# A change to a kernel

A Trainium2 kernel in raw Bass. Each change is traced through the code before it is run; then its result is given, and at the end why.

## The inputs

From the reference program:

~~~python
D_MODEL = 1024
BATCH = 1
SEQ = 512
DEPTH = 2
N_MIXERS = 2
N_GDN_LAYERS = (DEPTH + N_MIXERS - 1) // N_MIXERS
N_MLA_LAYERS = DEPTH // N_MIXERS
GDN_HEADS = 8
GDN_HEAD_DIM = 128
GDN_KEY_DIM = GDN_HEADS * GDN_HEAD_DIM
GDN_VALUE_DIM = GDN_HEADS * GDN_HEAD_DIM
GDN_CONV = 4
GDN_CHUNK = 64
GDN_IN = 2 * GDN_KEY_DIM + 2 * GDN_VALUE_DIM + 2 * GDN_HEADS
MLA_HEADS = 8
MLA_NOPE = 128
MLA_ROPE = 64
MLA_V = 128
MLA_Q_RANK = 384
MLA_KV_RANK = 256
MLA_IN = MLA_Q_RANK + MLA_KV_RANK + MLA_ROPE
ROPE_THETA = 10000.0
Q_BLOCK = 128
D_FF = ((8 * D_MODEL + 3 * 256 - 1) // (3 * 256)) * 256
N_MOD = 6
EPS = 1e-6
CHUNK = 64
MEM_LEN = 256
NEG_INF = -1e30
A_Q_HEADS = 8
A_KV_HEADS = 2
A_HEAD_DIM = 64
A_WINDOW = 128
A_WIN_CHUNKS = A_WINDOW // CHUNK
A_WIDTH = A_Q_HEADS * A_HEAD_DIM
B_HEADS = 4
B_KEY_DIM = 128
B_VAL_DIM = 128
B_WIDTH = B_HEADS * B_VAL_DIM
ROT_BASE = 10000.0
C_WIDTH = D_MODEL
C_CONV = 3
X_HEADS = 4
X_HEAD_DIM = D_MODEL // X_HEADS
ODD_IN = 4 * C_WIDTH
def setup_inputs(seed=0):
    out = dict(first_inputs(seed))
    for name, value in second_inputs(seed + 1).items():
        if name != "x":
            out[name + "_2"] = value
    return out
def setup_inputs(seed=0):
    import zlib
    import numpy as np
    out = dict(_drawn_inputs(seed))
    spreads = {}
    factors = {'gdn_norm_g': 3.212,
     'mla_q_norm_g': 8.0,
     'mla_kv_norm_g': 6.393,
     'e_norm_2': 5.453,
     'e_sink_2': 64.0,
     'o_norm_2': 17.451,
     'o_conv_b_2': 64.0,
     'c_norm_2': 8.0,
     'c_mem_norm_2': 8.0,
     'final_norm_2': 29.912}
    for name, (base, spread) in spreads.items():
        noise = np.random.default_rng([zlib.crc32(name.encode()), seed]).standard_normal(out[name].shape)
        drawn = base * np.exp(spread * noise) if base else spread * noise
        out[name] = __import__('jax').numpy.asarray(drawn.astype(out[name].dtype))
    for name, factor in factors.items():
        out[name] = (out[name] * factor).astype(out[name].dtype)
    return out
~~~

## The kernel

This version passes the check below. Parts that the changes do not touch are left out, as marked.

~~~python
from contextlib import ExitStack, contextmanager
import numpy as np
import concourse.bass as bass
from concourse import mybir
ALU = mybir.AluOpType
ACT = mybir.ActivationFunctionType
AX_X = mybir.AxisListType.X
F32 = mybir.dt.float32
F32R = mybir.dt.float32r
I32 = mybir.dt.int32
P = 128
T = 512
TT = T // P
# ... lines 14 to 24 left out
HALF = 64
TABLES = ["ident", "ones", "upto", "decay_neg", "strict", "causal_neg", "band_neg0", "band_neg1"]
HALF_TABLES = ["ident64"] + [f"level{n}" for n in range(6)]
def tables():
    i = np.arange(P)
    row, col = i[:, None], i[None, :]
# ... lines 31 to 40 left out
    row, col = i[:, None] % HALF, i[None, 0:HALF]
# ... lines 42 to 87 left out
VEC_ROWS = P + sum(n for _, n in VEC_B)
TWO_PI = 2 * np.pi
ADA_ROWS = 2
ADA_HEAD = 8
ADA_LAYER = 6 * D // (ADA_ROWS * P)
# ... lines 93 to 96 left out
class Own:
    def __init__(self, eng, sem):
        self.eng, self.sem, self.base, self.off, self.n = eng, sem, 0, 0, 0
    def __call__(self, ins):
        ins.then_inc(self.sem, 1)
# ... lines 102 to 108 left out
    def each(self, i, per, count, start=0):
# ... lines 110 to 115 left out
def build(nc, a, out):
    ctx = ExitStack()
    with ctx:
        def sb(name, shape, dt=F32):
            return ctx.enter_context(nc.sbuf_tensor(name, shape, dt))
        def sem(name):
            return ctx.enter_context(nc.semaphore(name))
# ... lines 123 to 137 left out
        tb = sb("tb", [P, 2, T])
        yt = sb("yt", [P, T])
        vraw, osq, ors, head_out = yt[:], A[:, 11], A[:, 10], A[:, 11]
        tab = sb("tab", [P, len(TABLES) * P + len(HALF_TABLES) * HALF])
        def table(name):
            if name in HALF_TABLES:
                at = len(TABLES) * P + HALF_TABLES.index(name) * HALF
                return tab[:, at:at + HALF]
            n = TABLES.index(name)
            return tab[:, n * P:(n + 1) * P]
        ident, ones = table("ident"), table("ones")
        vec = sb("vec", [P, 2 * P])
        at, col = 0, {}
        for group, base in ((VEC_A, 0), (VEC_B, P)):
            at = base
            for name, n in group:
                col[name] = vec[:, at:at + n]
                at += n
            assert at <= base + P
# ... lines 157 to 162 left out
        cw = sb("cw", [P, 24, 4])
        tok = sb("tok", [P, 5, TT, 8])
        tmp8 = sb("tmp8", [P, 4, TT, 8])
        inv = sb("inv", [P, 2, TT * HALF])
        Xs, XTs, Ps = inv[:, 0], inv[:, 1], A[:, 12, 0:TT * HALF]
        S = sb("S", [P, 2, P])
        mx, nm, esum, rinv = sb("mx", [P, 2]), sb("nm", [P, 2]), sb("esum", [P, 2]), sb("rinv", [P, 2])
        mss = sb("mss", [P, 4])
        emx, enm, esk, ers = (sb(n, [P, 2, 2]) for n in ("emx", "enm", "esk", "ers"))
        chunk_decay = sb("chunk_decay", [P, 8])
        banks = [ctx.enter_context(nc.psum_tensor(f"bank{n}", [P, T], F32)) for n in range(3)]
        B34 = ctx.enter_context(nc.psum_tensor("bank34", [P, 2, T], F32))
        B5, B6, B7 = (ctx.enter_context(nc.psum_tensor(f"bank{n}", [P, T], F32)) for n in (5, 6, 7))
        acc, SS, B3, B4 = banks[:2], banks[2], B34[:, 0], B34[:, 1]
        rstd, tn = B6, (B4, B5)
        late, late2 = A[:, 17], A[:, 16]
        e_q, e_g, e_k, e_v = (A[:, 6], A[:, 0]), (A[:, 7], A[:, 1]), (A[:, 4], A[:, 5]), A[:, 2]
        r_q, r_g, r_k, r_v, r_tok = (A[:, 3], WIDE[:, 0]), (A[:, 15], WIDE[:, 1]), A[:, 12], A[:, 13], A[:, 14]
        r_masked = (cbc[:, 0:T], cbc[:, T:2 * T])
        def e_slab(i, j):
            name = f"e_w{i}" if i >= 0 else "e_a0"
            return SLAB0[name] + j, USE0[name] // 2 + j // 2
        def r_slab(i, j):
            return e_slab(i, j + (2 if i < 3 else 0))
# ... lines 187 to 202 left out
        yt_ready, yh_ready, y_ready = sem("yt_ready"), sem("yh_ready"), sem("y_ready")
# ... lines 204 to 214 left out
        g = {n: sem("g_" + n) for n in (
            "abT", "ab", "gates", "gsum", "conv", "silu", "sq", "ss", "rn", "rows", "kb", "qn", "dec", "erow", "gram", "ktr",
            "vtr", "xt", "x", "xq", "p_ps", "p", "xp", "tok", "v", "wt_ps", "wt", "v_ps", "vn", "s_ps", "s", "o_ps", "osq", "oss",
            "ors", "gs", "qd", "edec", "zab", "azb", "sp", "eb", "gexp")}
        m = {n: sem("m_" + n) for n in (
            "c", "sq", "ss", "rs", "chi", "clo", "part", "q", "ang", "sin", "kvt", "vtok", "g", "mem")}
        block = ctx.enter_context(nc.Block())
        def slab_view(t, kc, cols=P):
            return t[:, 0:kc * cols].rearrange("p (k c) -> p k c", k=kc)
        def own_block(t, tile, b):
            return t[HALF * b:HALF * b + HALF, tile * P + HALF * b:tile * P + HALF * b + HALF]
        def half_block(t, tile, b):
            return t[HALF * b:HALF * b + HALF, tile * HALF:(tile + 1) * HALF]
        def by_cols(w, cols=P):
            return w.rearrange("(k p) (n c) -> n p k c", p=P, c=cols)
        @block.sync
        def _(sp):
            def load(s, src, kc, cols=P):
                if s >= 2:
                    sp.wait_ge(w_split, s - 1)
                sp.dma_start(slab_view(stage[s % 2], kc, cols), src).then_inc(w_loaded[s % 2], 16)
            def load_ada(n):
                if n >= 2:
                    sp.wait_ge(ada_summed, n - 1)
                rows = a["ada_t"][n // ADA_LAYER].rearrange("(n r p) k -> n p r k", p=P, r=ADA_ROWS)
                sp.dma_start(adaw[n % 2], rows[n % ADA_LAYER]).then_inc(ada_loaded[n % 2], 16)
# ... lines 241 to 261 left out
            sp.dma_start(cbc[:], a["c"].broadcast_to((P, D))).then_inc(c_in, 16)
            for n in range(2):
                load_ada(n)
            sp.dma_start(bc8[:, 0, :], a["gdn_a_log"].broadcast_to((P, 8))).then_inc(par_in, 16)
            sp.dma_start(bc8[:, 1, :], a["gdn_dt_bias"].broadcast_to((P, 8))).then_inc(par_in, 16)
            sp.dma_start(bc8[:, 2, :], a["e_sink_2"].broadcast_to((P, 8))).then_inc(par_in, 16)
# ... lines 268 to 333 left out
            rows = out[0].rearrange("(t p) d -> t p d", p=P)
            for t in range(TT):
                sp.wait_ge(scaled_out[t], 1)
                sp.dma_start(rows[t], otok[:, t]).then_inc(out_done, 16)
            sp.wait_ge(out_done, 16 * TT)
        @block.gpsimd
        def _(pool):
            def split(s, n):
# ... lines 342 to 347 left out
                pool.tensor_tensor(low[:, 0:n], raw[:, 0:n], high[:, 0:n].bitcast(F32), ALU.subtract).then_inc(w_split, 1)
# ... lines 349 to 361 left out
        def _(pe):
# ... lines 363 to 366 left out
            def halves(s, kc=KD, cols=P):
                return slab_view(wH[s % WSLOTS], kc, cols), slab_view(wL[s % WSLOTS], kc, cols)
# ... lines 369 to 376 left out
            def slab(s, slot, uses, xh, xl, kc=KD, n=T):
                pe.wait_ge(w_split, s + 1)
                free(slot, uses)
                product(acc[slot], s, xh, xl, kc, n).then_inc(slab_done, 1)
# ... lines 381 to 407 left out
            def turn_over(bank, tiles, width=P):
                for n, tile in enumerate(tiles):
                    mm = pe.transpose(bank[:, n * width:(n + 1) * width], tile, ident)
                return mm
            def norm_squares():
                for k in range(KD):
                    pe.wait_ge(sq_ready, k + 1)
                    pe.matmul(SS[:], ones, sq[:, k % 2, :], start=k == 0, stop=k == KD - 1).then_inc(ss_done, 1)
            def final_squares():
# ... lines 417 to 419 left out
                pe.matmul(B7[:], ones, tb[:, 0, :], start=False, stop=True).then_inc(fss_done, 1)
            def summed_squares(r):
                pe.wait_ge(sq_summed, SUM0[r] + 6)
                pe.matmul(SS[:], ones, sq[:, 1, :], start=True, stop=False).then_inc(ss_done, 1)
                pe.wait_ge(sq_ready, KD * r + KD)
                pe.matmul(SS[:], ones, sq[:, 0, :], start=False, stop=True).then_inc(ss_done, 1)
            def out_turn(k):
# ... lines 427 to 429 left out
                turn_over((B4, B5)[k % 2], [A[:, k, t * P:(t + 1) * P] for t in range(TT)]).then_inc(turned, 1)
# ... lines 431 to 488 left out
            rows = VEC_ROWS - P
            pe.transpose(B3[:, P:VEC_ROWS], A[0:rows, 17, 0:P], ident[0:rows, 0:rows]).then_inc(turned, 1)
            pe.wait_ge(x_in, 16)
            xtok = A[:, 0:8].rearrange("p (t a) c -> p t (a c)", t=TT)
            for k in range(KD):
                if k >= 2:
                    pe.wait_ge(x_ready, k - 1)
                turn_over((B4, B5)[k % 2], [xtok[:, t, k * P:(k + 1) * P] for t in range(TT)]).then_inc(turned, 1)
            norm_squares()
            pe.wait_ge(w_split, 2)
            for k in range(KD):
# ... lines 500 to 502 left out
                pe.matmul(B3[:], h, hL[:, k, :], start=False, stop=False)
                mm = pe.matmul(B3[:], l, hH[:, k, :], start=False, stop=k == KD - 1)
            mm.then_inc(slab_done, 2)
            def gates_of_tokens():
                pe.wait_ge(g["abT"], 1)
                for t in range(TT):
                    mm = pe.transpose(B3[:, 16 * t:16 * t + 16], A[0:16, 12, t * P:(t + 1) * P], ident[0:16, 0:16])
                mm.then_inc(g["ab"], 1)
            def gate_sums():
                pe.wait_ge(g["gates"], 1)
                gflat = tok[:, 4].rearrange("p t h -> p (t h)")
                pe.matmul(B4[:, 0:32], table("upto"), gflat, start=True, stop=True)
                pe.matmul(B4[:, 32:64], ones, gflat, start=True, stop=True).then_inc(g["gsum"], 1)
            q, k_, v, gs0, E, dec, gs1, LT, kdec, XT, ktok, wT, Pm, vn = (A[:, n] for n in range(14))
# ... lines 517 to 521 left out
            def head_squares(i):
                for j, bank in enumerate((B3, B7)):
                    pe.wait_ge(g["sq"], i * 2 + j + 1)
                    pe.matmul(bank[:], ones, sq[:, j, :], start=True, stop=True).then_inc(g["ss"], 1)
            def head_rows(i):
                if i:
                    pe.wait_ge(g["s"], i * 3)
                for t in range(TT):
                    pe.matmul(SS[:, t * P:(t + 1) * P], tok[:, 4, t, i:i + 1].broadcast_to((P, P)), table("upto"), start=True, stop=True)
                for t in range(TT):
                    mm = pe.matmul(B5[:, t * P:(t + 1) * P], tok[:, 1, t, i:i + 1].broadcast_to((P, P)), ident, start=True, stop=True)
                mm.then_inc(g["rows"], 1)
            def head(i, ahead):
# ... lines 535 to 544 stand in the diff
                fill(0, 5)
                pe.wait_ge(g["kb"], i + 1)
                for t in range(TT):
                    c = slice(t * P, (t + 1) * P)
                    mm = pe.matmul(B3[:, c], k_[:, c], Pm[:, c], start=True, stop=True)
                mm.then_inc(g["gram"], 1)
                fill(5, 7)
                pe.wait_ge(g["qn"], i + 1)
                if i:
                    pe.wait_ge(g["ors"], i)
                for t in range(TT):
                    c = slice(t * P, (t + 1) * P)
                    mm = pe.matmul(B4[:, c], k_[:, c], q[:, c], start=True, stop=True)
                mm.then_inc(g["gram"], 1)
# ... lines 559 to 569 stand in the diff
                            pe.wait_ge(yt_ready, i)
# ... lines 571 to 578 stand in the diff
                mm.then_inc(g["p_ps"], 1)
                fill(20, 22)
                pe.wait_ge(g["p"], i * 6 + 6)
                pe.wait_ge(g["xt"], i * 7 + 6)
                for t in range(TT):
                    mm = pe.matmul(half_block(B5, t, 0), half_block(Ps, t, 1), own_block(XT, t, 1), start=True, stop=True)
                mm.then_inc(g["xp"], 1)
# ... lines 586 to 588 left out
                for t in range(TT):
                    c = slice(t * P, (t + 1) * P)
                    mm = pe.matmul(B3[:, c], ktok[:, c], XT[:, c], start=True, stop=True)
# ... lines 592 to 594 left out
                for t in range(TT):
                    c = slice(t * P, (t + 1) * P)
                    mm = pe.matmul(B4[:, c], XT[:, c], v[:, c], start=True, stop=t == 0)
                    if t:
                        pe.wait_ge(g["wt"], i + 1)
                        pe.wait_ge(g["s"], i * 3 + t)
                        mm = pe.matmul(B4[:, c], wT[:, c], S[:, t % 2, :], start=False, stop=True)
                    mm.then_inc(g["v_ps"], 1)
                    if t:
                        pe.matmul(B6[:, c], S[:, t % 2, :], E[:, c], start=True, stop=False)
                    fill(24 + t, 25 + t)
                    pe.wait_ge(g["vn"], i * 4 + t + 1)
                    if t < TT - 1:
                        pe.matmul(B5[:, c], kdec[:, c], vn[:, c], start=True, stop=True).then_inc(g["s_ps"], 1)
                    mm = pe.matmul(B6[:, c], vn[:, c], attn[:, c], start=t == 0, stop=True)
# ... lines 610 to 615 left out
                pe.matmul(B4[:], ones, osq, start=True, stop=True).then_inc(g["oss"], 1)
# ... lines 617 to 638 left out
            def attend(base, units, score, widths, pv, fill=None):
                for u in range(units + 2):
                    if u < units:
                        pe.wait_ge(exp_done, base + u + 1)
                        score(u, (B3, B4)[u % 2]).then_inc(sc_ready, 1)
                    if 1 <= u <= units:
# ... lines 645 to 650 left out
                        turn_over((B5, B6)[w % 2], [Pb[:, t * P:(t + 1) * P] for t in range(widths[w])]).then_inc(tr_ready, 1)
# ... lines 652 to 656 left out
            def latent_q(i, n):
# ... lines 658 to 660 left out
                product(acc[n], SLAB0["mla"] + i * 3, cqH, cqL, 3, cols=256, at=P * n).then_inc(slab_done if n else m["part"], 1)
            def latent_pair(i, ahead):
# ... lines 663 to 665 left out
                product(SS, s0 + 1, cqH, cqL, 3).then_inc(slab_done, 1)
                pe.wait_ge(w_split, s0 + 3)
                for n in range(2):
                    free(n, u0 + 1)
                    product(acc[n], s0 + 2, ckH, ckL, 2, cols=512, at=P * n).then_inc(m["part"], 1)
# ... lines 671 to 715 left out
            turn_over(B7, [A[:, 1, t * P:(t + 1) * P] for t in range(TT)]).then_inc(m["kvt"], 1)
# ... lines 717 to 730 left out
            def window_turn(u):
# ... lines 732 to 736 left out
                turn_over(B5, [Pb[:, hh, b * P:(b + 1) * P] for hh in range(2) for b in range(n)]).then_inc(e_tr, 1)
            def window_values(u):
# ... lines 739 to 741 left out
                if t == 0:
                    pe.wait_ge(m["vtok"], 1)
                    if i:
                        pe.wait_ge(yt_ready, 8 + 2 * i - 1)
                for b in range(n):
                    for hh in range(2):
                        at = (t - n + 1 + b) * P + 64 * (i // 2)
# ... lines 749 to 751 left out
            def ret_turn(j):
# ... lines 753 to 755 left out
                turn_over(SS, [r_v[:, t * P:(t + 1) * P] for t in range(TT)]).then_inc(r_vt, 1)
# ... lines 757 to 764 left out
            def ret_values(j, t):
                if t == 0 and j:
                    pe.wait_ge(yt_ready, 8 + 2 * j)
# ... lines 768 to 770 left out
            def ret_squares(j):
                pe.wait_ge(r_osq, j + 1)
                pe.matmul(SS[:], ones, sq[:, 0, :], start=True, stop=True).then_inc(r_oss, 1)
            def e_window(i):
                cuts = (4, 4, 4) if i < 3 else (3, 3, 2)
                j, at = i - 1, 0
# ... lines 777 to 779 left out
                for t in range(TT):
                    u = i * TT + t
                    window_scores(u)
                    at = fill(cuts[0])
# ... lines 784 to 790 left out
                    at = fill(cuts[1])
# ... lines 792 to 800 left out
                    at = fill(cuts[2])
# ... lines 802 to 901 left out
        def _(act):
# ... lines 903 to 918 left out
            def rstd_of(r, out=rstd[:]):
                inv_sqrt(ss_done, SS0[r + 1], out, SS[:], 1.0 / D).then_inc(rstd_ready, 1)
# ... lines 921 to 950 left out
            def high_y(n, chunk, src=None):
                if src is None:
                    act.wait_ge(yt_ready, n - YT_SKIP[0] + 1)
# ... lines 954 to 956 left out
            def copy_sum(b, s, out, func=ACT.Copy, n=T, wait=slab_done):
# ... lines 958 to 960 left out
                act.activation(out, acc[b][:, 0:n], func).then_inc(taken[b], 1)
# ... lines 962 to 964 left out
            def memory_rows(r):
# ... lines 966 to 973 left out
                for t in range(2):
                    ins = act.activation(mtok[:, t], mtok[:, t], ACT.Copy, scale=mss[:, 2 + t:3 + t])
                ins.then_inc(m["mem"], 1)
# ... lines 977 to 996 left out
            for k in range(KD):
                act.wait_ge(turned, k + 2)
                act.activation(xT[:, k, :], (B4, B5)[k % 2][:], ACT.Copy).then_inc(x_ready, 1)
# ... lines 1000 to 1016 left out
            q, k_, v, gs0, E, dec, gs1, LT, kdec, XT, ktok, wT, Pm, vn = (A[:, n] for n in range(14))
            gs, attn = (gs0, gs1), dec
            pads = A[:, 14:18].rearrange("p a c -> p (a c)")[:, 0:3 * 516].rearrange("p (n c) -> p n c", n=3)
            def head_sum(i, j):
# ... lines 1021 to 1023 left out
                if i:
                    act.wait_ge(*((g["qd"], i), (g["ktr"], i), (g["vtr"], i))[j])
                act.activation(row, acc[b][:], ACT.Copy, scale=cw[:, j * 8 + i, 3:4]).then_inc(taken[b], 1)
# ... lines 1027 to 1033 left out
            def head_rnorms(i):
                for j, (bank, times) in enumerate(((B3, 1.0), (B7, P ** -0.5))):
                    inv_sqrt(g["ss"], i * 2 + j + 1, tb[:, j, :], bank[:], 1.0, times, load=False).then_inc(g["rn"], 1)
            def head_gate(i):
                copy_sum(1, SLAB0["gdn"] + i * 4 + 3, gs[i % 2])
            def head_start(i):
# ... lines 1040 to 1042 left out
                act.activation(E, SS[:], ACT.Exp).then_inc(g["erow"], 1)
            def head_end(i):
                inv_sqrt(g["oss"], i + 1, ors, B4[:], 1.0 / P, load=False).then_inc(g["ors"], 1)
                act.wait_ge(yt_ready, i + 1)
                high_y(i, i, head_out)
            def head(i, ahead):
# ... lines 1049 to 1057 left out
                act.activation(wT, B3[:], ACT.Copy, scale=-1.0).then_inc(g["wt"], 1)
                for t in range(TT):
                    c = slice(t * P, (t + 1) * P)
                    act.wait_ge(g["v_ps"], i * 4 + t + 1)
                    act.activation(vn[:, c], B4[:, c], ACT.Copy).then_inc(g["vn"], 1)
# ... lines 1063 to 1074 left out
                act.activation(osq, B6[:], ACT.Square).then_inc(g["osq"], 1)
# ... lines 1076 to 1097 left out
            act.dma_start(A[:, 11].bitcast(I32), a["positions"].broadcast_to((P, T))).then_inc(wide_in, 16)
            act.dma_start(WIDE[:, 2:8], a["wide"].rearrange("p (a c) -> p a c", c=T)).then_inc(wide_in, 16)
# ... lines 1100 to 1107 left out
            inv_sqrt(m["ss"], 3, tb[:, 0, :], B3[:], 1.0 / 384).then_inc(m["rs"], 1)
            inv_sqrt(m["ss"], 5, tb[:, 1, :], B4[:], 1.0 / 256, load=False).then_inc(m["rs"], 1)
# ... lines 1110 to 1113 left out
            def attend(base, units, scale, widths, pt=None):
                for u in range(units + 1):
# ... lines 1116 to 1121 left out
                    if u >= 1:
# ... lines 1123 to 1125 left out
                        if pt is None:
                            act.wait_ge(pv_done, base + w + 1)
                            act.activation(A[:, PT[w % 2], 0:n], (B5, B6)[w % 2][:, 0:n], ACT.Copy).then_inc(pt_ready, 1)
# ... lines 1129 to 1152 left out
            act.activation(A[:, 2], B7[:], ACT.Copy).then_inc(m["vtok"], 1)
# ... lines 1154 to 1165 left out
            def window_copy(u):
# ... lines 1167 to 1170 left out
                act.activation(A[:, PT[u % 2], 0:n], B5[:, 0:n], ACT.Copy).then_inc(e_pt, 1)
# ... lines 1172 to 1177 left out
            def ret_norm(j):
                act.wait_ge(r_pv, j * 4 + 4)
                act.activation(sq[:, 0, :], B6[:], ACT.Square).then_inc(r_osq, 1)
                inv_sqrt(r_oss, j + 1, tb[:, 1, :], SS[:], 1.0 / P, load=False).then_inc(r_ors, 1)
                high_y(17 + 2 * j, 4 + j)
            def e_window(i):
# ... lines 1184 to 1205 left out
                if i < 4:
                    act.wait_ge(r_vt, i + 1)
                    act.activation(r_tok, SS[:], ACT.Copy).then_inc(r_vtok, 1)
# ... lines 1209 to 1248 left out
            inv_sqrt(ss_done, SS0[9], mss[:, 0:TT], SS[:, 0:TT], 1.0 / D, load=False).then_inc(rstd_ready, 1)
# ... lines 1250 to 1253 left out
        def _(dve):
# ... lines 1255 to 1259 left out
            def tiles(t):
                return t.rearrange("p (t c) -> p t c", c=P)
            def on_tiles(t, width=P):
                return t.unsqueeze(1).broadcast_to((P, TT, width))
            def ada_sum(n, rows=range(ADA_ROWS)):
                if 0 in rows:
                    dve.wait_ge(ada_loaded[n % 2], (n // 2 + 1) * 16)
                for row in rows:
                    at, w = n * ADA_ROWS + row, adaw[n % 2][:, row]
                    ins = dve.tensor_tensor_reduce(out=w, in0=w, in1=cbc[:], scale=1.0, scalar=vec[:, at:at + 1], op0=ALU.mult,
                                                   op1=ALU.add, accum_out=modT[:, at:at + 1])
                if ADA_ROWS - 1 in rows:
                    ins.then_inc(ada_summed, 1)
            def gain_of(n, gain, at):
                dve.wait_ge(ada_summed, (at + 8) // ADA_ROWS)
                own(dve.scalar_tensor_tensor(out=gainA[:, n], in0=modT[:, at:at + 8], scalar=1.0, in1=gain,
                                             op0=ALU.add, op1=ALU.mult))
            def norm(which, gain, shift):
# ... lines 1278 to 1283 left out
                def low(k, j):
                    dve.wait_ge(hh_ready, 8 * n + k + 1)
                    dve.scalar_tensor_tensor(out=hL[:, k, :], in0=tn[j][:], scalar=shift[:, k:k + 1],
                                             in1=hH[:, k, :].bitcast(F32), op0=ALU.add, op1=ALU.subtract).then_inc(h_ready, 1)
# ... lines 1288 to 1297 left out
            def residual(name, gate, r=None, gain=None, norm=None, final=False):
# ... lines 1299 to 1311 left out
                for k in range(KD):
# ... lines 1313 to 1315 left out
                    if gain is not None:
# ... lines 1317 to 1319 left out
                        dve.scalar_tensor_tensor(out=hL[:, k, :], in0=xT[:, k, :], scalar=gain[:, k:k + 1],
                                                 in1=hH[:, k, :].bitcast(F32), op0=ALU.mult, op1=ALU.subtract).then_inc(h_ready, 1)
# ... lines 1322 to 1326 left out
            def low_y(n, chunk, src=None):
                dve.wait_ge(yh_ready, n + 1)
                dve.tensor_tensor(yL[:, chunk, :], yt[:] if src is None else src, yH[:, chunk, :].bitcast(F32),
                                  ALU.subtract).then_inc(y_ready, 1)
                dve.wait_ge(y_ready, n + 1)
            def memory_low(r, n):
                dve.wait_ge(x_memhi, r * 8 + 2 * n + 2)
                for k in range(2):
                    f = 2 * n + k
                    dve.scalar_tensor_tensor(out=memL[:, f], in0=(B3, B7)[n % 2][:, k * MEM:(k + 1) * MEM],
                                             scalar=col[f"cm{r}"][:, f:f + 1], in1=memH[:, f].bitcast(F32),
                                             op0=ALU.mult, op1=ALU.subtract).then_inc(x_memt, 1)
            def ffn(f):
                for part, (k0, n) in enumerate(PARTS):
                    s0, u0 = SLAB0[f"f{f}{part}up"], USE0[f"f{f}{part}up"] // 2
                    for i in range(n):
# ... lines 1343 to 1348 left out
                        dve.tensor_tensor(A[:, 1], acc[1][:], A[:, 0], ALU.mult).then_inc(taken[1], 1)
                        dve.wait_ge(sil_ready, done)
                        dve.tensor_tensor(uL[:, i, :], A[:, 1], uH[:, i, :].bitcast(F32), ALU.subtract).then_inc(u_ready, 1)
# ... lines 1352 to 1361 left out
            dve.tensor_copy(vec[:, 0:VEC_ROWS], B3[:, 0:VEC_ROWS]).then_inc(vec_ready, 1)
# ... lines 1363 to 1371 left out
            dve.tensor_copy(A[0:16, 12], B3[0:16, :]).then_inc(g["abT"], 1)
            dve.wait_ge(par_in, 64)
            dve.wait_ge(g["ab"], 1)
            own(dve.tensor_tensor(tmp8[:, 1], ab[:, :, 0:8], bc8[:, 1, :].unsqueeze(1).broadcast_to((P, TT, 8)), ALU.add))
# ... lines 1376 to 1386 left out
            dve.scalar_tensor_tensor(out=tok[:, 4], in0=tmp8[:, 1], scalar=-1.0,
                                     in1=bc8[:, 0, :].unsqueeze(1).broadcast_to((P, TT, 8)),
                                     op0=ALU.mult, op1=ALU.mult).then_inc(g["gates"], 1)
            dve.wait_ge(g["gexp"], 1)
            own(dve.tensor_copy(tok[:, 0], B4[:, 0:32].rearrange("p (t h) -> p t h", h=8)))
            own.settle()
            dve.tensor_tensor(tok[:, 3], B4[:, 32:64].rearrange("p (t h) -> p t h", h=8), tok[:, 0], ALU.subtract)\
               .then_inc(g["zab"], 2)
            dve.wait_ge(g["gexp"], 2)
            own(dve.tensor_tensor(tok[:, 2], tok[:, 1], tmp8[:, 0], ALU.mult))
            pads = A[:, 14:18].rearrange("p a c -> p (a c)")[:, 0:3 * 516].rearrange("p (n c) -> p n c", n=3)
            own(dve.memset(pads[:, :, 0:3], 0.0))
            own.settle()
            q, k_, v, gs0, E, dec, gs1, LT, kdec, XT, ktok, wT, Pm, vn = (A[:, n] for n in range(14))
            gs, attn = (gs0, gs1), dec
            gl = chunk_decay
            def halves(t):
                return t.rearrange("p (t c) -> p t c", c=HALF)
            own(dve.memset(tiles(XT)[HALF:P, :, 0:HALF], 0.0))
            own.settle()
            def conv(i, j, taps):
                row = (q, k_, vraw)[j]
                if 2 in taps:
                    dve.wait_ge(taken[j % 2], USE0["gdn"] // 2 + i * 2 + j // 2 + 2)
                for tap in taps:
                    own.settle()
                    ins = dve.scalar_tensor_tensor(out=row, in0=pads[:, j, tap:tap + T], scalar=cw[:, j * 8 + i, tap:tap + 1],
                                                   in1=row, op0=ALU.mult, op1=ALU.add)
                    own(ins) if tap else ins.then_inc(g["conv"], 1)
            def head_start(i):
                dve.wait_ge(g["rows"], i + 1)
                for t in range(TT):
                    c = slice(t * P, (t + 1) * P)
                    ins = dve.scalar_tensor_tensor(out=dec[:, c], in0=SS[:, c], scalar=tok[:, 0, t, i:i + 1], in1=table("decay_neg"),
                                                   op0=ALU.subtract, op1=ALU.add)
                ins.then_inc(g["dec"], 1)
# ... lines 1423 to 1425 left out
                dve.tensor_tensor(Pm, B5[:], k_, ALU.mult).then_inc(g["kb"], 1)
                dve.wait_ge(g["rn"], i * 2 + 2)
                dve.tensor_tensor(q, q, tb[:, 1, :], ALU.mult).then_inc(g["qn"], 1)
            def head_end(i):
                dve.wait_ge(g["ors"], i + 1)
                dve.wait_ge(g["gs"], i + 1)
                own(dve.scalar_tensor_tensor(out=vn, in0=B6[:], scalar=col["gdn_norm"], in1=ors, op0=ALU.mult, op1=ALU.mult))
                own.settle()
                dve.tensor_tensor(head_out, vn, gs[i % 2], ALU.mult).then_inc(yt_ready, 1)
            def ada_rows(i):
                for r in range(3 * i, 3 * i + 3):
                    ada_sum(ADA_HEAD + r // 2, (r % 2,))
            def head(i, ahead):
                dve.wait_ge(g["edec"], i + 1)
                dve.wait_ge(g["gram"], i * 2 + 1)
# ... lines 1441 to 1448 stand in the diff
                dve.wait_ge(g["erow"], i + 1)
                own(dve.tensor_copy(gl[:, 0:TT], tiles(E)[:, :, P - 1]))
                if i:
                    head_end(i - 1)
                own.settle()
                dve.wait_ge(g["xp"], i * 7 + 1)
                dve.tensor_copy(Xs, B5[:, 0:TT * HALF]).then_inc(g["x"], 1)
                dve.wait_ge(g["gram"], i * 2 + 2)
                own(dve.tensor_tensor(attn, B4[:], dec, ALU.mult))
                if i:
                    low_y(i - 1, i - 1, head_out)
                dve.wait_ge(g["qn"], i + 1)
                own.settle()
                def kv_scaled(out, bank, n):
                    return dve.tensor_tensor(tiles(out), tiles(bank[:]), per_tile(tok[:, n, :, i]), ALU.mult)
                def between(n):
                    if n == 1:
                        dve.wait_ge(g["ktr"], i + 1)
                        kv_scaled(ktok, B7, 2).then_inc(g["tok"], 1)
                    elif n == 2:
                        dve.tensor_tensor(E, E, q, ALU.mult).then_inc(g["qd"], 1)
                    elif n == 3:
                        dve.wait_ge(g["vtr"], i + 1)
                        kv_scaled(v, B6, 1).then_inc(g["v"], 1)
                    elif n == 4 and ahead:
                        conv(i + 1, 0, (2, 1))
                    elif n == 5 and ahead:
                        conv(i + 1, 1, (2,))
                def below(n):
                    if n == 1:
                        own(kv_scaled(kdec, B7, 3))
                    elif n == 4 and ahead:
                        conv(i + 1, 0, (0,))
                    elif n == 5 and ahead:
                        conv(i + 1, 1, (1,))
                for n in range(1, 6):
                    dve.wait_ge(g["p_ps"], i * 6 + n)
                    dve.tensor_tensor(halves(Ps), halves(B3[:, 0:TT * HALF]), on_tiles(table(f"level{n}"), HALF), ALU.mult)\
                       .then_inc(g["p"], 1)
                    between(n)
                    rows = slice(0, P if n < 5 else HALF)
                    dve.wait_ge(g["x"], i * 6 + n)
                    dve.wait_ge(g["xq"], i * 5 + n)
                    dve.tensor_tensor(Xs[rows], Xs[rows], B4[rows, 0:TT * HALF], ALU.subtract).then_inc(g["x"], 1)
                    dve.wait_ge(g["xt"], i * 7 + n)
                    dve.wait_ge(g["xp"], i * 7 + n + 1)
                    if n < 5:
# ... lines 1496 to 1503 stand in the diff
                dve.wait_ge(g["p_ps"], i * 6 + 6)
                dve.tensor_copy(Ps[HALF:P], B3[HALF:P, 0:TT * HALF]).then_inc(g["p"], 1)
                if ahead:
                    conv(i + 1, 1, (0,))
                dve.wait_ge(g["xp"], i * 7 + 7)
                dve.tensor_scalar(tiles(XT)[0:HALF, :, HALF:P], halves(B5[0:HALF, 0:TT * HALF]), -1.0, None, ALU.mult).then_inc(g["xt"], 1)
                own.settle()
                for t in range(TT - 1):
                    c = slice(t * P, (t + 1) * P)
                    dve.wait_ge(g["s_ps"], i * 3 + t + 1)
                    if t == 0:
                        ins = dve.tensor_copy(S[:, 1, :], B5[:, c])
                    else:
                        dve.wait_ge(g["s"], i * 3 + t)
                        ins = dve.scalar_tensor_tensor(out=S[:, (t + 1) % 2, :], in0=S[:, t % 2, :], scalar=gl[:, t:t + 1],
                                                       in1=B5[:, c], op0=ALU.mult, op1=ALU.add)
                    ins.then_inc(g["s"], 1)
# ... lines 1521 to 1566 left out
            def rotate(out, turned_part, bank, cos, sin, width, done):
                own(dve.tensor_tensor(out, bank[:], cos, ALU.mult))
                for p0 in range(0, P, width):
                    to = p0 + width if p0 // width % 2 == 0 else p0 - width
                    ins = dve.tensor_tensor(turned_part[to:to + width, :], bank[p0:p0 + width, :], sin[p0:p0 + width, :], ALU.mult)
# ... lines 1572 to 1574 left out
            rotate(yt[:], A[:, 17], acc[1], WIDE[:, 0], WIDE[:, 1], 32, lambda ins: ins.then_inc(taken[1], 1))
# ... lines 1576 to 1579 left out
            for j in range(5):
# ... lines 1581 to 1585 left out
                dve.tensor_tensor(hL[:, j, :], A[:, j], hH[:, j, :].bitcast(F32), ALU.subtract).then_inc(m["clo"], 1)
# ... lines 1587 to 1631 left out
            def window_max(u):
# ... lines 1633 to 1635 left out
                first = TABLES.index("band_neg1" if t == 0 else "band_neg0") * P
# ... lines 1637 to 1646 left out
            def window_scale(u):
# ... lines 1648 to 1654 left out
                dve.tensor_tensor(Pb, Pb, ers[:, b].unsqueeze(2).broadcast_to((P, 2, n)), ALU.mult).then_inc(e_pn, 1)
            def window_y(i):
                dve.wait_ge(e_pv, i * TT + TT)
                dve.wait_ge(e_sil, i + 1)
                dve.tensor_tensor(yt[:], B7[:], e_g[i % 2], ALU.mult).then_inc(yt_ready, 1)
            def ret_rotate(i, j):
                s, u = r_slab(i, j)
                dve.wait_ge(slab_done, s + 1)
                rotate((r_q[i % 2], r_k)[j], tb[:, 0, :], acc[j], WIDE[:, 2], WIDE[:, 3], 64, lambda ins: ins.then_inc(taken[j], 1))
# ... lines 1664 to 1669 left out
            def ret_mask(j, t):
# ... lines 1671 to 1674 left out
                dve.tensor_tensor(r_masked[t % 2][:, 0:n], SS[:, 0:n], WIDE[:, 4 + j, 0:n], ALU.mult).then_inc(r_scm, 1)
            def ret_y(j):
# ... lines 1677 to 1680 left out
                dve.tensor_tensor(yt[:], yt[:], r_g[j % 2], ALU.mult).then_inc(yt_ready, 1)
# ... lines 1682 to 1743 left out
            def cross(r):
                def values(s):
                    for c in range(2):
                        dve.wait_ge(slab_done, s + c + 1)
                        dve.tensor_copy(A[:, 4, c * MEM:(c + 1) * MEM], acc[c][:, 0:MEM]).then_inc(taken[c], 1)
# ... lines 1749 to 1754 left out
                def turn(i):
# ... lines 1756 to 1759 left out
                    dve.tensor_copy(A[:, 3], B7[:]).then_inc(x_vtok, 1)
# ... lines 1761 to 1772 left out
            for i in range(0, 8):
# ... lines 1774 to 1778 left out
                dve.tensor_tensor(pads[:, 0, 2:2 + T], acc[0][:], A[:, 1], ALU.mult).then_inc(taken[0], 1)
# ... lines 1780 to 1793 left out
                dve.tensor_tensor(yt[:], A[:, 4], A[:, 2], ALU.mult).then_inc(yt_ready, 1)
# ... lines 1795 to 1851 left out
~~~

## The check

Each version is built for the chip and then run in the instruction-level simulator with its race detector on. The run must end, and the outputs must be finite and agree with the reference within bounds. A version can fail by a data race, a semaphore race, a deadlock, NaN or inf, wrong values, a read of memory that it has not written, or a refusal by the build. The simulator fills memory that was never written with NaN and refuses most reads of bytes that still belong to an earlier tile.

## Change 1, to the kernel above

~~~diff
--- before.py
+++ after.py
@@ -535,10 +535,12 @@
                 def fill(*chunks):
                     if ahead:
                         head_sums(i + 1, range(*chunks))
-                def blocks(bank, lhs, left, rhs, right, bs=(0, 1)):
+                def blocks(bank, lhs, left, rhs, right, take, put, bs=(0, 1)):
                     for t in range(TT):
                         for b in bs:
-                            mm = pe.matmul(half_block(bank, t, b), left(lhs, t, b), right(rhs, t, b), start=True, stop=True)
+                            at = b ^ (t % 2 & take)
+                            mm = pe.matmul(half_block(bank, t, b ^ (t % 2 & put)), left(lhs, t, at), right(rhs, t, at),
+                                           start=True, stop=True)
                     return mm
                 def on_ident(rhs, t, b):
                     return rhs[HALF * b:HALF * b + HALF, HALF * b:HALF * b + HALF]
@@ -559,11 +561,11 @@
                 turn_over(B7, [k_[:, t * P:(t + 1) * P] for t in range(TT)]).then_inc(g["ktr"], 1)
                 fill(7, 8)
                 pe.wait_ge(g["xt"], i * 7 + 1)
-                blocks(B5, XTs, half_block, ident, on_ident).then_inc(g["xp"], 1)
+                blocks(B5, XTs, half_block, ident, on_ident, 1, 0).then_inc(g["xp"], 1)
                 fill(8, 10)
                 for n in range(1, 6):
                     pe.wait_ge(g["x"], i * 6 + n)
-                    blocks(B3, LT, own_block, Xs, half_block).then_inc(g["p_ps"], 1)
+                    blocks(B3, LT, own_block, Xs, half_block, 0, 1).then_inc(g["p_ps"], 1)
                     fill(8 + 2 * n, 10 + 2 * n)
                     if n == 2:
                         if i:
@@ -571,8 +573,8 @@
                         turn_over(B6, [vraw[:, t * P:(t + 1) * P] for t in range(TT)]).then_inc(g["vtr"], 1)
                     pe.wait_ge(g["p"], i * 6 + n)
                     pe.wait_ge(g["xt"], i * 7 + n)
-                    blocks(B4, XTs, half_block, Ps, half_block, (0, 1) if n < 5 else (0,)).then_inc(g["xq"], 1)
-                    blocks(B5, Ps, half_block, XTs, half_block).then_inc(g["xp"], 1)
+                    blocks(B4, XTs, half_block, Ps, half_block, 1, 0, (0, 1) if n < 5 else (0,)).then_inc(g["xq"], 1)
+                    blocks(B5, Ps, half_block, XTs, half_block, 1, 1).then_inc(g["xp"], 1)
                 pe.wait_ge(g["x"], i * 6 + 6)
                 for t in range(TT):
                     mm = pe.matmul(half_block(B3, t, 1), LT[0:HALF, t * P + HALF:(t + 1) * P], half_block(Xs, t, 0), start=True, stop=True)
@@ -1441,8 +1443,10 @@
                 own(dve.tensor_tensor(LT, B3[:], dec, ALU.mult))
                 own.settle()
                 for b in range(2):
-                    r = slice(HALF * b, HALF * b + HALF)
-                    own(dve.tensor_tensor(halves(XTs)[r], tiles(LT)[r, :, r], on_tiles(table("level0"), HALF)[r], ALU.mult))
+                    r, other = slice(HALF * b, HALF * b + HALF), slice(HALF * (1 - b), HALF * (1 - b) + HALF)
+                    for odd, to in ((0, r), (1, other)):
+                        own(dve.tensor_tensor(halves(XTs)[to, odd::2], tiles(LT)[r, odd::2, r],
+                                              on_tiles(table("level0"), HALF)[r, odd::2], ALU.mult))
                 own.settle()
                 dve.tensor_tensor(halves(XTs), on_tiles(table("ident64"), HALF), halves(XTs), ALU.subtract).then_inc(g["xt"], 1)
                 own(dve.tensor_tensor(tiles(LT), tiles(LT), on_tiles(table("strict")), ALU.mult))
@@ -1496,8 +1500,10 @@
                         dve.tensor_tensor(XTs, XTs, B5[:, 0:TT * HALF], ALU.subtract).then_inc(g["xt"], 1)
                     else:
                         for b in range(2):
-                            r = slice(HALF * b, HALF * b + HALF)
-                            ins = own(dve.tensor_tensor(tiles(XT)[r, :, r], halves(XTs)[r], halves(B5[:, 0:TT * HALF])[r], ALU.subtract))
+                            r, other = slice(HALF * b, HALF * b + HALF), slice(HALF * (1 - b), HALF * (1 - b) + HALF)
+                            for odd, at in ((0, r), (1, other)):
+                                own(dve.tensor_tensor(tiles(XT)[r, odd::2, r], halves(XTs)[at, odd::2],
+                                                      halves(B5[:, 0:TT * HALF])[at, odd::2], ALU.subtract))
                         own.settle()
                         dve.sem_inc(g["xt"], 1)
                     below(n)
~~~

### Trace

1. The hunks, in order.
- Hunk 1, PE `blocks`: new arguments `take`, `put`. The operands are read at half `at = b ^ (t % 2 & take)` and the output goes to half `b ^ (t % 2 & put)`.
- Hunk 2: `blocks(B5, XTs, ident)` gets take 1, put 0. `blocks(B3, LT, Xs)` gets take 0, put 1.
- Hunk 3: `blocks(B4, XTs, Ps)` gets take 1, put 0. `blocks(B5, Ps, XTs)` gets take 1, put 1.
- Hunk 4, DVE: the first write of `XTs` is split into even and odd tiles, and odd tiles go to `other`. Four `own` instructions replace two.
- Hunk 5, DVE at n = 5: the write of `XT` reads `XTs` and `B5` at `other` for odd tiles. Again four `own` instructions replace two.

2. Precedence and layout. `%` binds tighter than `&`, so `t % 2 & take` is 1 only for odd t with take = 1. With TT = 4, tiles 1 and 3 swap. "Swapped" below means that block b of an odd tile lies in partitions 64·(1−b) to 64·(1−b)+63. Even tiles are unchanged.

3. Hunk 4 values. `halves(XTs)[to, odd::2]` is [64, 2, 64], as are `tiles(LT)[r, odd::2, r]` and the broadcast `level0` slice. For b = 0, odd = 1, the output is partitions 64–127, tiles 1 and 3. The four instructions cover both halves of all four tiles, so `XTs` is fully written before `ident64 − XTs` reads it. The line `row, col = i[:, None] % HALF, i[None, 0:HALF]` makes the half tables repeat over both halves, unless the omitted lines 42–87 break that. On that reading `ident64` and `level{n}` apply equally to swapped data. Both SBUF inputs start at `r`; only the output start moves. Afterwards `XTs` is swapped.

4. The first `blocks(B5, XTs, ident, 1, 0)`. At t = 1, b = 0: at = 1, lhsT is `XTs[64:128, 64:128]`, which is logical block 0, rhs is `ident[64:128, 64:128]`, and the output is `B5[0:64, 64:128]`. So `B5` is unswapped, and `tensor_copy(Xs, B5...)` leaves `Xs` unswapped. Both operands start at partition 64 and the output at 0. The Trainium skill, TensorE: Matmul & The Clock Gate, takes the row from the operands' start and the column from the output's start, each at 0/32/64/96, so tile (64, 0) is legal.

5. Level loop values.
- `B3` with take 0, put 1 reads unswapped `LT` and `Xs` and writes swapped, so `Ps = B3 * level{n}` is swapped.
- `B4` with take 1, put 0 reads swapped `XTs` and `Ps` and writes unswapped, matching `Xs[rows] − B4[rows]`. At n = 5, `bs=(0,)` writes logical block 0 into partitions 0–63 for every t, matching `rows = slice(0, HALF)`.
- `B5` with take 1, put 1: at t = 1, b = 0 it reads half 1 and writes half 1, so it is swapped, matching `XTs − B5`.
- Hunk 5 reads `at` and writes `XT[r]`, so `XT` is unswapped. `XTs` (SBUF) and `B5` (PSUM) start at the same partition, and only one input is PSUM.
- After the loop, `half_block(Xs, t, 0)`, the `Ps[HALF:P]` copy and `own_block(XT, t, 1)` all use unswapped data.
The arithmetic is consistent.

6. Semaphores. Each `blocks` call still increments once, on its last matmul. `g["xt"]` still gets 1 + 4 + 1 + 1 = 7 per head, which matches `i * 7`. The `own` count grows by 4 per head. The bodies of `settle` and `each` are left out. The printed `own.settle()` follows both new groups, before `ident64 − XTs` and before `sem_inc(g["xt"], 1)`. Within each group the writes are disjoint in partition or tile, and none reads another's output.

7. DVE neighbours. The Trainium skill, VectorE: DVE Perf Modes, ties both the hang and the refusal NCC_IBIR297 to two SBUF inputs with different start partitions. Hunk 4 has both inputs at `r` and hunk 5 has one SBUF input, so neither case arises.

8. PSUM zero regions. Every matmul in `blocks` has `start=True, stop=True` and writes its own partitions and columns. No accumulation group is open in `B3`, `B4` or `B5` during the level loop in the printed lines. Clearing written-bits changes no data.

9. Do two row tiles now write one bank × quadrant with nothing between them? The Trainium skill, PSUM — Partial Sum Buffer, states that different row tiles may not access one bank at the same time, that software must synchronise them, and that two such writes of one tiling mode into one bank × quadrant raise the collision error (measured at 4 or more fp32 columns). Write (row half → output half).
- Before the change every `blocks` matmul was (0→0) or (1→1). Quadrants 0–1 received only row tile 0 and quadrants 2–3 only row tile 64.
- After, first `B5` call: t0 (0→0), (1→1); t1 (1→0), (0→1); t2 (0→0), (1→1); t3 (1→0), (0→1).
- Partitions 0–63 of bank `B5` are thus written by row tile 0 at t0 (columns 0–63) and by row tile 64 at t1 (columns 64–127), two instructions later. Partitions 64–127 are written by row tile 64 at t0, b = 1, and by row tile 0 at t1, b = 1.
- No `wait_ge` and no increment stands inside `blocks`. Each matmul writes 64 fp32 columns. Queue order fixes the start order, but matmuls on different row tiles run concurrently.
The suspicion stands: same bank, same quadrants, different row tiles, unordered.

10. The other calls.
- `B3` (take 0, put 1): t0 (0→0), (1→1); t1 (0→1), (1→0). Here t0, b = 1 and t1, b = 0 are adjacent instructions on row tiles 64 and 0, both into partitions 64–127. This repeats for n = 1 to 5.
- `B4` (take 1, put 0) follows the pattern of step 9. At n = 5 it is (0→0), (1→0), (0→0), (1→0): four consecutive matmuls alternating row tiles into partitions 0–63.
- `B5` (take 1, put 1) stays (0→0) or (1→1), so no quadrant sees two row tiles in that call.

11. Is the unchanged `half_block(B3, t, 1)` product a counter-example? It writes partitions 64–127 from row tile 0 after level 5 wrote them, but `pe.wait_ge(g["x"], i * 6 + 6)` precedes it. That count follows the DVE read of `B3` behind `g["p_ps"]`, so the earlier writes have completed. The old code never paired two row tiles on one quadrant without a wait in the printed lines.

12. Weighing. Shapes, operands, values and semaphore counts hold, so refusal, deadlock, NaN and wrong values are not indicated. The one fault is the unsynchronised pair of TensorE writes from different row tiles into one bank × quadrant. It is present on every head and is first met at head 0 in `blocks(B5, XTs, half_block, ident, on_ident, 1, 0)`, between t = 0 and t = 1. The Trainium skill does not say whether the race detector models this pair, which leaves room for a pass. The forecast is a PSUM bank conflict reported as a data race.

Verdict before the run: it fails with a data race (chance of passing: 36 in 100).

### Result

The version failed with a data race.

~~~text
PsumBankConflict: PSUM bank conflict (core 0): PE WRITE(bank5) and the earlier PE WRITE(bank5) both use PSUM bank 5, partitions 0-31, and nothing orders them: the earlier instruction is PE instruction #215 and engine PE is only synchronized with PE instructions through #197. PSUM collision: two Tensor Engine matmuls from different row tiles (stationary operands at SBUF partitions 0 and 64, tiling mode 64x64) write the same PSUM bank quadrant (partitions 0-63 and 0-63) without ordering. The PE array runs different row tiles of one tiling mode concurrently; on trn2 this is NRT error 1004 (PSUM_COLLISION) at 4 or more fp32 columns per matmul and silently wrong sums at 1-2 columns.
Prior Instruction I-2821 :  PE Matmult wait:S[g_xt]>=1 out=[dt.float32@bank5_set:[[512, 64], [1, 64]]] in=[dt.float32@tab_set:[[1472, 64], [1, 64]], dt.float32@inv_set+256:[[512, 64], [1, 64]]] start_tensor_calc=True stop_tensor_calc=True tile_size=(64, 64) tile_position=(0, 0) 
Current Instruction I-2823 :  PE Matmult out=[dt.float32@bank5_set+64:[[512, 64], [1, 64]]] in=[dt.float32@tab_set+94272:[[1472, 64], [1, 64]], dt.float32@inv_set+33088:[[512, 64], [1, 64]]] start_tensor_calc=True stop_tensor_calc=True tile_size=(64, 64) tile_position=(64, 0) 
~~~

## Trying a fix

Step 9 found it: I-2821 is t = 0, b = 0 of the first `B5` call, at tile_position (0, 0); I-2823 is t = 1, b = 0, at (64, 0). A completion wait must separate even from odd tiles wherever `take` differs from `put`; step 10's `B3` and `B4` calls included.

~~~diff
--- before.py
+++ after.py
@@ -216,5 +216,5 @@
             "abT", "ab", "gates", "gsum", "conv", "silu", "sq", "ss", "rn", "rows", "kb", "qn", "dec", "erow", "gram", "ktr",
             "vtr", "xt", "x", "xq", "p_ps", "p", "xp", "tok", "v", "wt_ps", "wt", "v_ps", "vn", "s_ps", "s", "o_ps", "osq", "oss",
-            "ors", "gs", "qd", "edec", "zab", "azb", "sp", "eb", "gexp")}
+            "ors", "gs", "qd", "edec", "zab", "azb", "sp", "eb", "gexp", "even")}
         m = {n: sem("m_" + n) for n in (
             "c", "sq", "ss", "rs", "chi", "clo", "part", "q", "ang", "sin", "kvt", "vtok", "g", "mem")}
@@ -536,10 +536,16 @@
                     if ahead:
                         head_sums(i + 1, range(*chunks))
+                evens = [i * 11]
                 def blocks(bank, lhs, left, rhs, right, take, put, bs=(0, 1)):
-                    for t in range(TT):
-                        for b in bs:
-                            at = b ^ (t % 2 & take)
-                            mm = pe.matmul(half_block(bank, t, b ^ (t % 2 & put)), left(lhs, t, at), right(rhs, t, at),
-                                           start=True, stop=True)
+                    for odd in range(2):
+                        if odd and take != put:
+                            mm.then_inc(g["even"], 1)
+                            evens[0] += 1
+                            pe.wait_ge(g["even"], evens[0])
+                        for t in range(odd, TT, 2):
+                            for b in bs:
+                                at = b ^ (t % 2 & take)
+                                mm = pe.matmul(half_block(bank, t, b ^ (t % 2 & put)), left(lhs, t, at), right(rhs, t, at),
+                                               start=True, stop=True)
                     return mm
                 def on_ident(rhs, t, b):
~~~

Within either parity each output half has one row tile; the wait on `g["even"]` orders the two parities. Per head the count grows by 1 + 5 · 2 = 11, matching `i * 11`. Later writes to each bank already wait behind the DVE's reads. The swapped layout stays, though the parities no longer overlap in crossed calls. One more semaphore must fit, and a fault in the swapped values could still show; both seem unlikely. Chance of passing: 88 in 100.

The patched version passed the check.

The pass confirms that the wait on `g["even"]`, with all even tiles issued before the odd ones, removes the reported conflict; the wait in the `B3` and `B4` calls was not tested alone, and the patched version was not run on a chip. The patch cures the fault and gives up overlap between even and odd tiles in the crossed calls. "A completion wait must separate" is too strong: sending the two parities to separate banks would also do. No other place needs mending in the printed lines.

## Why change 1 failed

The deciding rule, stated alike by the message and by the Trainium skill, PSUM — Partial Sum Buffer: different row tiles of one tiling mode must not write one bank quadrant unsynchronised, even at disjoint columns. At 64 columns a chip raises error 1004 where the two writes meet in time, so it is exposed too. In `blocks` before the change, operand half equalled output half, so within a call each quadrant saw one row tile.

The trace in hindsight. Step 9 decided it and named the reported pair. Steps 3 and 6 rested on left-out lines (the half tables; the body of `settle`). The doubt in step 12 is settled: the detector models this pair. The further conflicts of step 10, in the `B3` and `B4` calls, were never reported, because the first `B5` call stopped the run; the patched version orders them by the same wait. It keeps the take/put values and the DVE lines of the change, so its pass supports the value reading of steps 3 to 5, in the simulator only.

To carry over. When a change lets a tiled matmul's operand start partition differ from its output start partition, list row tile against bank and quadrant for each matmul in the run. Two row tiles of one tiling mode on one bank quadrant need a wait or an explicit drain between them, even at disjoint columns, or must be sent to separate banks or quadrants.
